# A change to a kernel

A Trainium2 kernel in Tile for eight cores. Each change is traced through the code before it is run; then its result is given, and at the end why.

## The inputs

From the reference program:

~~~python
D_MODEL = 2048
BATCH = 1
SEQ = 256
DEPTH = 1
CTX_LEN = 256
GRID_W = 64
Q_BLOCK = 128
ROPE_THETA = 10000.0
NORM_EPS = 1e-6
MLA_HEADS = 8
MLA_Q_LORA = 768
MLA_KV_LORA = 512
MLA_NOPE = 128
MLA_ROPE = 64
MLA_V = 128
GQA_HEADS = 8
GQA_KV_HEADS = 2
GQA_HEAD_DIM = 128
D_FF = 5632
CONV_W = 3
N_BRANCH = 2
KV_COLS = MLA_KV_LORA + MLA_ROPE + 2 * GQA_KV_HEADS * GQA_HEAD_DIM
Q_COLS = MLA_Q_LORA + GQA_HEADS * GQA_HEAD_DIM
GATE_COLS = N_BRANCH * D_MODEL
IN_COLS = KV_COLS + Q_COLS + GATE_COLS
KV_SPLITS = [MLA_KV_LORA, MLA_KV_LORA + MLA_ROPE, MLA_KV_LORA + MLA_ROPE + GQA_KV_HEADS * GQA_HEAD_DIM]
kernel_name = "hybrid_mla_gqa_convffn_dit_prefix"
_drawn_inputs = setup_float32
def setup_float32(seed: int = 0) -> dict:
    key = jax.random.key(0)
    ks = jax.random.split(key, 24)
    f32 = jnp.float32
    def nrm(k, shape, scale):
        return jax.random.normal(k, shape, f32) * scale
    def gain(k, shape):
        return 1.0 + 0.01 * jax.random.normal(k, shape, f32)
    L, D = DEPTH, D_MODEL
    return {
        "x": nrm(ks[0], (BATCH, SEQ, D), 1.0),
        "c": nrm(ks[1], (BATCH, D), 1.0),
        "ctx": nrm(ks[2], (BATCH, CTX_LEN, D), 1.0),
        "c_ctx": nrm(ks[3], (D,), 0.5),
        "w_ada": nrm(ks[4], (L, D, 6 * D), 0.5 * D ** -0.5),
        "b_ada": nrm(ks[5], (L, 6 * D), 0.01),
        "norm1_g": gain(ks[6], (L, D)),
        "w_in": nrm(ks[7], (L, D, IN_COLS), D ** -0.5),
        "mla_q_norm_g": gain(ks[8], (L, MLA_Q_LORA)),
        "w_q_up": nrm(ks[9], (L, MLA_Q_LORA, MLA_HEADS * (MLA_NOPE + MLA_ROPE)), MLA_Q_LORA ** -0.5),
        "mla_kv_norm_g": gain(ks[10], (L, MLA_KV_LORA)),
        "w_kv_up": nrm(ks[11], (L, MLA_KV_LORA, MLA_HEADS * (MLA_NOPE + MLA_V)), MLA_KV_LORA ** -0.5),
        "gqa_q_norm_g": gain(ks[12], (L, GQA_HEAD_DIM)),
        "gqa_k_norm_g": gain(ks[13], (L, GQA_HEAD_DIM)),
        "w_br_a": nrm(ks[14], (L, MLA_HEADS * MLA_V, D), (MLA_HEADS * MLA_V) ** -0.5),
        "w_br_b": nrm(ks[15], (L, GQA_HEADS * GQA_HEAD_DIM, D), (GQA_HEADS * GQA_HEAD_DIM) ** -0.5),
        "w_out": nrm(ks[16], (L, D, D), D ** -0.5),
        "norm2_g": gain(ks[17], (L, D)),
        "w_up": nrm(ks[18], (L, D, 2 * D_FF), D ** -0.5),
        "conv_w": nrm(ks[19], (L, CONV_W, 2 * D_FF), CONV_W ** -0.5),
        "conv_b": nrm(ks[20], (L, 2 * D_FF), 0.01),
        "w_down": nrm(ks[21], (L, D_FF, D), D_FF ** -0.5),
        "final_norm_g": gain(ks[22], (D,)),
    }
def setup_float32(seed=0):
    import zlib
    import numpy as np
    out = dict(_drawn_inputs(seed))
    spreads = {}
    factors = {'ctx': 4.397,
     'c_ctx': 3.467,
     'b_ada': 6.384,
     'norm1_g': 8.0,
     'mla_q_norm_g': 8.0,
     'w_q_up': 4.285,
     'mla_kv_norm_g': 8.0,
     'gqa_q_norm_g': 8.0,
     'gqa_k_norm_g': 8.0,
     'norm2_g': 8.0,
     'conv_b': 8.0,
     'final_norm_g': 5.664}
    for name, (base, spread) in spreads.items():
        noise = np.random.default_rng([zlib.crc32(name.encode()), seed]).standard_normal(out[name].shape)
        drawn = base * np.exp(spread * noise) if base else spread * noise
        out[name] = __import__('jax').numpy.asarray(drawn.astype(out[name].dtype))
    for name, factor in factors.items():
        out[name] = (out[name] * factor).astype(out[name].dtype)
    return out
def setup_inputs():
    return {k: jnp.asarray(v).astype(jnp.bfloat16) for k, v in setup_float32(0).items()}
~~~

## The kernel

This version passes the check below. Parts that the changes do not touch are left out, as marked.

~~~python
import numpy as np
import ml_dtypes
import concourse.bass as bass
import concourse.tile as tile
from concourse import mybir
F32 = mybir.dt.float32
BF = mybir.dt.bfloat16
H = mybir.dt.float16
I32 = mybir.dt.int32
ACT = mybir.ActivationFunctionType
ALU = mybir.AluOpType
AX = mybir.AxisListType
P = 128
EPS = 1e-6
RG = [list(range(8))]
def input_shard_spec():
    m = ("core_a", "core_b", "hbm")
    return {
        "ctx": (None, m, None),
        "c": (None, m),
        "c_ctx": (m,),
        "w_ada": (None, m, None),
# ... lines 23 to 30 left out
def _tables():
    t = np.arange(256)
    row, col = (t // 64).astype(np.float32), (t % 64).astype(np.float32)
    def cs(rot):
# ... lines 35 to 37 left out
        C = np.zeros((rot, 256), np.float32)
        S = np.zeros((rot, 256), np.float32)
        R = np.zeros((rot, rot), np.float32)
# ... lines 41 to 45 left out
                S[sl] = np.sin(ang)
            for i in range(q):
                R[a * 2 * q + i, a * 2 * q + q + i] = -1.0
                R[a * 2 * q + q + i, a * 2 * q + i] = 1.0
        return C, S, R
    Ca, Sa, Ra = cs(64)
    Cb, Sb, Rb = cs(128)
    def factors(C):
        rot = C.shape[0]
        A, B = np.ones((rot, 4), np.float32), np.ones((rot, 64), np.float32)
        A[:rot // 2], B[rot // 2:] = C[:rot // 2, ::64], C[rot // 2:, :64]
        return np.concatenate([A, B], 1)
    fa, ga, fb, gb = factors(Ca), factors(Sa), factors(Cb), factors(Sb)
    c2 = np.concatenate([fb, gb, np.concatenate([fa, ga], 0), np.concatenate([fa, fa], 0), np.concatenate([ga, ga], 0)], 1)
    return c2.astype(np.float16)
def kernel(tc, ins, outs):
    nc = tc.nc
    out = outs[0]
    c2d = nc.inline_tensor(_tables(), name="const_b")
    sy, ve, sc, pe, gp = nc.sync, nc.vector, nc.scalar, nc.tensor, nc.gpsimd
    r_sc = sc.partition_id()
    r_pe = pe.partition_id()
    r_ve = ve.partition_id()
    r_gp = gp.partition_id()
    from contextlib import ExitStack
    with ExitStack() as es:
        es.enter_context(tc.manual_schedule(engines={mybir.EngineType.SP, mybir.EngineType.PE, mybir.EngineType.Activation,
                                                       mybir.EngineType.Pool}))
        sb = es.enter_context(tc.tile_pool(name="sb", bufs=1))
        ps = es.enter_context(tc.tile_pool(name="ps", bufs=1, space=bass.MemoryType.PSUM))
        wk = es.enter_context(tc.tile_pool(name="wk", bufs=2))
        def T(shape, dt, name, tag=None):
            return sb.tile(shape, dt, name=name, tag=tag or name)
        def mm_bank(name="mmb"):
            return ps.tile([P, 512], F32, name=name, tag="mm", bufs=6)
        def tr_bank(dt, n, name="trb"):
            return ps.tile([P, n], dt, name=name, tag="tr", bufs=2)
        G1 = T([P, 8272], H, "G1")
        G2 = T([P, 6240], H, "G2")
        G3 = T([P, 4160], H, "G3")
        g_ada1 = T([P, 8, 64], H, "g_ada1")
        g_ada2 = T([P, 512], H, "g_ada2")
        def blk(G, lo, n):
            return G[:, lo:lo + 8 * n].rearrange("p (r f) -> p r f", r=8)
        g_xn = [blk(G1, 4096 * i, 512) for i in range(2)]
        g_y0, g_yp = [blk(G1, 0, 128), blk(G1, 1024, 128)], [blk(G1, 2048, 128), blk(G1, 3072, 64), blk(G1, 3584, 64)]
        g_f0, g_fp = [blk(G1, 4096, 128), blk(G1, 5120, 130)], [blk(G1, 6176, 128), blk(G1, 7200, 64), blk(G1, 7712, 70)]
        g_u = blk(G2, 0, 520)
        g_c = blk(G2, 4160, 260)
        g_m = [blk(G2, 2048 * i, 256) for i in range(2)]
        g_o = [blk(G3, 2048 * i, 256) for i in range(2)]
        g_x1 = [blk(G3, 0, 256), blk(G3, 2048, 260)]
        g_a2, g_a5, g_ag = blk(g_ada2, 0, 16), blk(g_ada2, 128, 32), blk(g_ada2, 384, 16)
        def dep(ins_, after):
            for a in after:
                tc.add_manual_dep(ins_.ins, a.ins.name, mybir.DependencyInfo(mybir.DependencyClass.Sync, mybir.DependencyReason.DATA),
                                  reason="queue order")
        held = {}
        def load(dst, src, after=(), eng=None):
            i = (eng or sy).dma_start(out=dst, in_=src)
            dep(i, list(after))
            return i
        c1 = T([P, 256], H, "c1")
        xr = T([P, 2, 512], BF, "xr")
        load(xr[:, 0, :], ins["x"][0, bass.ds(r_sc * 32, 32), :].rearrange("t (q f) -> (t q) f", q=4), eng=sc)
        sc.preload_act_table_set("natural_log_exp_and_others")
        cc_ = T([P, 2, 2], BF, "cc")
        wada_d = ins["w_ada"][0].rearrange("(p j) c -> p j c", j=2)
        adaw = []
        for ch in range(6):
            adaw.append(T([P, 2, 2048], BF, "adaw%d" % ch, tag=["A1", "A0"][ch]) if ch < 2 else None)
        def load_ada(ch, after=(), h=None):
            if adaw[ch] is None:
                adaw[ch] = T([P, 2, 2048], BF, "adaw%d" % ch, tag=["A1", "A0", "A2", "A3", "big5", "wg1"][ch])
            o, n = (0, 2048) if h is None else h if isinstance(h, tuple) else (h * 1024, 1024)
            return load(adaw[ch][:, :, o:o + n], wada_d[:, :, ch * 2048 + o:ch * 2048 + o + n], after)
        load_ada(1, (), (0, 1024))
        load(xr[:, 1, :], ins["ctx"][0].rearrange("t (q f) -> (t q) f", q=4))
        load(cc_[:, 0, :], ins["c"][0].rearrange("(p j) -> p j", j=2))
        load(cc_[:, 1, :], ins["c_ctx"][:].rearrange("(p j) -> p j", j=2))
        load_ada(1, (), (1024, 1024))
        load_ada(0)
        ident, ones = c1[:, 0:128], c1[:, 128:256]
        idb = T([P, P], BF, "idb")
        id32 = T([P, P], F32, "id32")
        blk32 = T([P, P], F32, "blk32")
        ve.memset(ident, 0.0)
        ve.memset(blk32[:], 1.0)
        ve.memset(ones, 1.0)
        gp.affine_select(out=ident, in_=ident, compare_op=ALU.not_equal, fill=1.0, base=0, pattern=[[-1, P]], channel_multiplier=1)
        b4 = blk32[:].rearrange("p (a b) -> p a b", b=4)
        gp.affine_select(out=b4, in_=b4, compare_op=ALU.is_ge, fill=0.0, base=0, pattern=[[-4, 32], [0, 4]], channel_multiplier=1)
        gp.affine_select(out=b4, in_=b4, compare_op=ALU.is_ge, fill=0.0, base=3, pattern=[[4, 32], [0, 4]], channel_multiplier=-1)
        ve.tensor_copy(idb[:], ident)
        ve.tensor_copy(id32[:], ident)
        v1 = T([112, P], BF, "v1")
        load(v1[0:96, :], ins["b_ada"][0].rearrange("(b p) -> b p", p=P))
# ... lines 143 to 159 left out
        es.enter_context(nc.allow_low_precision(reason="fp16 activations"))
        cm = tc.collective(replica_groups=RG, sems=24, shared_outs=[G1[:], G2[:], G3[:], g_ada1[:], g_ada2[:]])
        cc = es.enter_context(cm)
        sems = list(cc.sems)
        def gather(dst, src, i, a2a=False):
            kw = dict(rearrange="R p S f -> S p R f") if a2a else dict(repeat="R p f -> S p R f")
            if src.dtype == H:
                src, d32 = src.bitcast(F32), dst.bitcast(F32)
            else:
                d32 = dst
            inc = cc.remote_dma_broadcast_einops(d32, src, remote_sem=sems[i], **kw)
            cc.wait_inc(sems[i], inc, acquire=[dst])
        epst = T([P, 3], F32, "epst")
        for i, f in enumerate((1.0, 128.0, 192.0)):
            ve.memset(epst[:, i:i + 1], EPS * f)
        def rsqrt(dst, src, scale, kind=0):
            f = (1.0, 128.0, 192.0)[kind]
            sc.activation(dst, src, ACT.Ln, bias=epst[:, kind:kind + 1], scale=scale * f)
            sc.activation(dst, dst, ACT.Exp, scale=-0.5)
        def warm(n, rhs=None):
            pw = ps.tile([P, 512], F32, name="pw", tag="tr", bufs=2)
            for _ in range(n):
                pe.matmul(pw[:, 0:256], ident, c1[:, 0:256] if rhs is None else rhs, start=True, stop=True)
        rot = T([P, 3, 128], H, "rot")
        idg = ident.rearrange("p (a h q) -> p a h q", a=2, h=2)
        idk = c1[0:64, 0:64].rearrange("p (a h q) -> p a h q", a=2, h=2)
        og = rot[:, 0].rearrange("p (a h q) -> p a h q", a=2, h=2)
# ... lines 187 to 201 left out
        for v in (0, 1):
            sq = wk.tile([P, 512], H, name="sqx", tag="pp")
# ... lines 204 to 207 left out
        pss_ = tr_bank(F32, 512, "pss_")
        pe.matmul(pss_[:, 0:2], blk32[:], ss[:], start=True, stop=True)
        rsqrt(rs[:], pss_[:, 0:2], 1.0 / 2048)
        for v in range(2):
            ve.tensor_scalar_mul(dg[:, v, :], ident, rs[:, v:v + 1])
        for v in range(2):
            pxv = mm_bank("pxv")
            for b in range(4):
                pe.matmul(pxv[:, b * 128:(b + 1) * 128], xr[:, v, b * 128:(b + 1) * 128], dg[:, v, :], start=True, stop=True)
            px.append(pxv)
        for h in range(2):
            for v in range(2):
                o = xnt[:, h * 512:(h + 1) * 512].rearrange("p (q b v t) -> p v q b t", q=2, b=4, v=2)[:, v]
                i = px[v][:].rearrange("p (b t q) -> p q b t", b=4, q=4)[:, 2 * h:2 * h + 2]
                for q in range(2):
                    if v == 0:
                        ve.tensor_copy(o[:, q], i[:, q])
                    else:
                        sc.activation(o[:, q], i[:, q], ACT.Copy)
            if h == 0:
                gather(g_xn[0], xnt[:, 0:512], 0)
        sc.activation(ce[:], ccf, ACT.Exp, scale=-1.0)
        ve.tensor_scalar_add(ce[:], ce[:], 1.0)
# ... lines 231 to 235 left out
        ve.tensor_tensor(sct[:, :, 2:4].rearrange("p j v -> p v j"), cf[:], sct[:, :, 0:2].rearrange("p j v -> p v j"), ALU.subtract)
        pa = mm_bank("pa")
        for ch in (1, 0):
            for b in range(16):
# ... lines 240 to 246 left out
        ve.tensor_tensor(ada1[:].rearrange("p (b v) -> p b v", v=2), ada1f[:].rearrange("p (b v) -> p b v", v=2), pav[:, :, 1], ALU.add)
        gather(g_ada1[:], ada1[:], 2)
        gather(g_xn[1], xnt[:, 512:1024], 1)
        v1t = T([P, 112], F32, "v1t")
        pv = tr_bank(BF, 1024, "pv")
# ... lines 252 to 258 left out
        def vcol(n, i=0, k=1):
            w, o = voff[n]
            return vt[w][:, o + i:o + i + k]
# ... lines 262 to 266 left out
        load(c2[:], c2d[:])
        def expand(src, name):
            t = T([P, 256], H, name)
            gp.tensor_tensor(t[:].rearrange("p (r c) -> p r c", r=4), src[:, 0:4].unsqueeze(2).to_broadcast([P, 4, 64]),
                             src[:, 4:68].unsqueeze(1).to_broadcast([P, 4, 64]), ALU.mult)
            return t[:]
        load(wu[2][:], win[:, :, bass.ds(r_sp * 128 + 1856, 128)])
        vl = T([11, 4, P], BF, "vl")
        vn = T([18, P], BF, "vn")
        def load_vecs():
            a0 = r_sp * 704
            for m0, c0, n, w in ((0, 0, 5, 128), (6, 5632, 5, 128), (5, 640, 1, 64), (5, 5632 + 640, 1, 64)):
                p0 = 64 if c0 == 5632 + 640 else 0
                load(vl[m0:m0 + n, 0:3, p0:p0 + w], ins["conv_w"][0][:, bass.ds(a0 + c0, n * w)].rearrange("k (b p) -> b k p", p=w))
                load(vl[m0:m0 + n, 3, p0:p0 + w], ins["conv_b"][0][bass.ds(a0 + c0, n * w)].rearrange("(b p) -> b p", p=w))
            load(vn[0:16, :], ins["norm2_g"][0].rearrange("(b p) -> b p", p=P))
            load(vn[16:18, :], ins["final_norm_g"][:].rearrange("(b p) -> b p", p=P))
# ... lines 284 to 292 left out
        for j in range(16):
            gx = g_xn[j // 8].rearrange("p r (j v t) -> p j v r t", j=8, v=2)[:, j % 8]
            for v in (0, 1):
                o = z[:, j, 0:256] if v == 1 else z[:, j, 256:512]
                o = o.rearrange("p (r t) -> p r t", r=8)
                if v == 1 and j in (4, 7, 10, 13):
                    gp.tensor_scalar(o, gx[:, v], am[:, v, j:j + 1], am[:, v, 16 + j:17 + j], ALU.mult, ALU.add)
                elif v == 0 or j in (2, 14):
# ... lines 301 to 306 left out
        def stats(pstile, dstbuf):
            sq = wk.tile([P, 256], H, name="sq", tag="sq")
            sc.activation(sq[:], pstile[:, 0:256], ACT.Square)
            pt = tr_bank(F32, 512, "pst")
            for t in range(2):
                pe.matmul(pt[:, t:t + 1], sq[:, t * 128:(t + 1) * 128], ones[:, 0:1], start=True, stop=True)
            return ve.tensor_copy(dstbuf, pt[:, 0:2])
        ug = T([P, 3], F32, "ug")
        ve.tensor_copy(ug[:, 0:2], v2t[:, bass.ds(ve.snap((r_ve // 2) * 2 + voff["mla_kv_norm_g"][1]), 2)])
        ve.tensor_copy(ug[:, 2:3], v2t[:, bass.ds(ve.snap(r_ve + voff["mla_q_norm_g"][1]), 1)])
        su = T([P, 520], H, "su01")
        pus = [mm_bank("pu") for _ in range(2)]
        for j in range(16):
            for i in range(2):
                pe.matmul(pus[i][:, 0:256], wu[0][:, j, i * 128:(i + 1) * 128], z[:, j, bass.ds(half, 256)], start=j == 0, stop=j == 15)
        pc = mm_bank("pc")
        for j in range(16):
            if j == 2:
                for i in range(2):
                    ve.tensor_scalar_mul(su[:, i * 256:(i + 1) * 256], pus[i][:, 0:256], ug[:, i:i + 1])
                    done_u = stats(pus[i], su[:, 512 + 4 * i:516 + 4 * i].bitcast(F32))
                gather(g_u, su[:], 3)
            pe.matmul(pc[:, 0:256], wu[1][:, j, :], z[:, j, bass.ds(lat6, 256)], start=j == 0, stop=j == 15)
        pq = mm_bank("pq")
        suc = T([P, 260], H, "suc")
        for j in range(16):
            if j == 6:
                ve.tensor_scalar_mul(suc[:, 0:256], pc[:, 0:256], ug[:, 2:3])
                done_c = stats(pc, suc[:, 256:260].bitcast(F32))
                gather(g_c, suc[:], 4)
            pe.matmul(pq[:, 0:256], wu[2][:, j, :], z[:, j, 256:512], start=j == 0, stop=j == 15)
        wkv = T([P, 4, 256], BF, "wkv")
# ... lines 339 to 342 left out
        wbr = [T([P, 8, 256], BF, "wbr%d" % b) for b in range(2)]
        def load_g(b, lo, hi, after=()):
            return load(wg[b][:, lo:hi], win[:, lo:hi, bass.ds(r_sp * 256 + 2880 + 2048 * b, 256)], after)
        def load_br(b, after=()):
            return load(wbr[b][:], ins[("w_br_a", "w_br_b")[b]][0].rearrange("(j p) c -> p j c", p=P), after)
# ... lines 348 to 350 left out
        def tap(k, m):
            return vlt[:, 16 * k + m:16 * k + m + 1]
        def load_mid(after):
            load(wo[:], ins["w_out"][0].rearrange("(j p) c -> p j c", p=P), [after])
            load_ada(2, (), 1)
# ... lines 356 to 372 left out
        pr = tr_bank(F32, 512, "pr")
        pe.matmul(pr[:, 0:256], rotg, qg[:], start=True, stop=True)
        qbr = T([P, 256], H, "qbr")
        tmp = wk.tile([P, 256], F32, name="ropet", tag="f32t", bufs=4)
# ... lines 377 to 389 left out
        prg = tr_bank(F32, 512, "prg")
        pe.matmul(prg[:, 0:256], rotg, g_u[:, 5, bass.ds(kvp, 256)], start=True, stop=True)
        ve.tensor_tensor(qbr[:], qbr[:], tmp[:], ALU.add)
        t1 = wk.tile([P, 256], F32, name="ropet", tag="f32t", bufs=4)
        t2 = wk.tile([P, 256], F32, name="ropeu", tag="f32u")
# ... lines 395 to 398 left out
        def bcast_rk(o, name):
            pb = mm_bank(name)
            for t in range(4):
                pe.matmul(pb[:, t * 128:(t + 1) * 128], rkh[:, o + t:o + t + 1].to_broadcast([P, P]), ident, start=True, stop=True)
            return pb
        so = T([P, 2, 256], H, "so")
        vraw = T([P, 2, 256], H, "vraw")
        tq, kC, kS = [expand(c2[:, 136 + 68 * i:204 + 68 * i], n) for i, n in enumerate(("tq", "kC", "kS"))]
        wqr = T([P, 6, 128], BF, "wqr")
        gp.tensor_copy(wqr[:, :, 0:64], wq[:, :, 128:192])
# ... lines 409 to 414 left out
        rkb = T([P, 512], F32, "rkb")
        sc.activation(rkb[:], pbg[:], ACT.Copy)
        rkvb = T([P, 512], F32, "rkvb", tag="rbc")
        sc.activation(rkvb[:], pbk[:], ACT.Copy)
        def ckv(i, h=None):
            s = g_u[:, 2 * (i // 2):2 * (i // 2) + 2, (i % 2) * 256:(i % 2) * 256 + 256]
            return s if h is None else s[:, h]
# ... lines 422 to 431 left out
        pe.matmul(prk[:, 0:256], rotk, g_c[0:64, 7, 0:256], start=True, stop=True)
        pk = mm_bank("pk")
        for i in range(4):
            pe.matmul(pk[:].rearrange("p (h t) -> p h t", h=2), wkv[:, i, 0:128], ckv(i), start=i == 0, stop=i == 3)
        def row_max(pss, rscale, qt, nm, cols=None):
            mx = wk.tile([P, 1], F32, name="mx", tag="mx" + nm)
            if cols is None:
                ve.tensor_reduce(mx[:], pss[:], AX.X, ALU.max)
            else:
                ve.tensor_tensor_reduce(pss[:], pss[:], cols, 1.0, -3.0e38, ALU.mult, ALU.max, mx[:])
            ve.scalar_tensor_tensor(mx[:], mx[:], -1.0, rscale[:, qt:qt + 1], ALU.mult, ALU.mult)
            return mx
        def expo(pss, rscale, qt, nm, mx):
            pp = wk.tile([P, 512], H, name="pp", tag="pp" if nm == "a" else "ppb")
            sm = wk.tile([P, 1], F32, name="sm", tag="sm" + nm)
            return pp, sm, sc.activation(pp[:], pss[:], ACT.Exp, bias=mx[:], scale=rscale[:, qt:qt + 1], accum_out=sm[:])
        def inv(sm, nm):
            ve.reciprocal(sm[:], sm[:])
            di = wk.tile([P, 128], H, name="di", tag="di" + nm)
            ve.tensor_scalar_mul(di[:], ident, sm[:])
            return di
        def turn_mm(pp, di):
            pt = mm_bank("ppt")
            for kt in range(4):
                pe.matmul(pt[:, kt * 128:(kt + 1) * 128], pp[:, kt * 128:(kt + 1) * 128], di[:], start=True, stop=True)
            return pt
        def turn_cp(pT, pt, qt, on_act):
            o, i = pT[:, :, qt * 128:(qt + 1) * 128], pt[:].rearrange("p (k q) -> p k q", k=4)
            if on_act:
                sc.activation(o, i, ACT.Copy)
            else:
                ve.tensor_copy(o, i)
        def av(vtl, pT, osl):
            po = mm_bank("po")
            for kt in range(4):
                mm = pe.matmul(po[:, 0:256], vtl[:, kt, :], pT[:, kt, :], start=kt == 0, stop=kt == 3)
            ve.tensor_copy(osl, po[:, 0:256])
            return mm
        kp = T([P, 512], H, "kp")
        sc.activation(kp[:, 0:256], pd[:, 0:256], ACT.Copy)
        mxb = [row_max(sb_[qt], qbs, qt, "b", rkb[:]) for qt in range(2)]
        eb = [expo(sb_[qt], qbs, qt, "b", mxb[qt]) for qt in range(2)]
# ... lines 474 to 479 left out
        t1 = wk.tile([P, 256], F32, name="ropet", tag="f32t", bufs=4)
        t2 = wk.tile([P, 256], F32, name="ropeu", tag="f32u")
# ... lines 482 to 485 left out
        ve.tensor_tensor(kp[:, 256:512], t1[:], t2[:], ALU.add)
        pqn = mm_bank("pqn")
        for i in range(6):
            pe.matmul(pqn[:, 0:256], wq[:, i, 0:128], g_c[:, i, 0:256], start=i == 0, stop=i == 5)
        pvt = tr_bank(H, 1024, "pvt")
        for t in range(4):
            pe.transpose(pvt[:, t * 128:(t + 1) * 128], vraw[:, t // 2, (t % 2) * 128:(t % 2) * 128 + 128], ident)
        pqr = mm_bank("pqr")
        for i in range(6):
            pe.matmul(pqr[:, 0:256], wqr[:, i, :], g_c[:, i, 0:256], start=i == 0, stop=i == 5)
        gates = T([P, 2, 2, 256], H, "gates")
        def gate_steps():
            for m in range(2):
                for b in (1, 0):
                    pg = tr_bank(F32, 512, "pg")
                    for j in range(16):
                        pe.matmul(pg[:, 0:256], wg[b][:, j, m * 128:(m + 1) * 128], z[:, j, 256:512], start=j == 0, stop=j == 15)
                        if j == 15:
                            sc.activation(gates[:, b, m, :], pg[:, 0:256], ACT.Tanh, scale=0.5)
                        yield
        gsteps = gate_steps()
        def gate_mm(n):
            for _ in range(n):
                next(gsteps)
        gate_mm(4)
        qn = T([P, 256], H, "qn")
        sc.activation(qn[:], pqn[:, 0:256], ACT.Copy)
        vb = T([P, 4, 128], H, "vb")
        sc.activation(vb[:], pvt[:, 0:512].rearrange("p (k q) -> p k q", k=4), ACT.Copy)
        dib = [inv(eb[0][1], "b")]
        qp = T([P, 256], H, "qp")
# ... lines 517 to 519 left out
        for qt in range(2):
            pss = mm_bank("pssa")
            for n, (qq, kk) in enumerate(((qn, kn), (qp, kp))):
                pe.matmul(pss[:], qq[:, qt * 128:(qt + 1) * 128], kk[:], start=n == 0, stop=n == 1)
            sa_.append(pss)
        ptb = [turn_mm(eb[qt][0], dib[qt]) for qt in range(2)]
        pvv = mm_bank("pvv")
        for t in range(4):
            for i in range(4):
# ... lines 529 to 532 left out
        turn_cp(pTb, ptb[0], 0, False)
        turn_cp(pTb, ptb[1], 1, True)
        dia = [inv(ea[0][1], "a")]
        va = T([P, 4, 128], H, "va")
        ve.tensor_tensor(va[:], pvv[:].rearrange("p (t d) -> p t d", t=4), rkv.unsqueeze(2).to_broadcast([P, 4, 128]), ALU.mult)
        dia.append(inv(ea[1][1], "a"))
        pTa = T([P, 4, 256], H, "pTa")
        gate_mm(4)
        turn_cp(pTa, turn_mm(ea[0][0], dia[0]), 0, True)
        gate_mm(4)
        turn_cp(pTa, turn_mm(ea[1][0], dia[1]), 1, True)
        av(vb, pTb, so[:, 1, :])
        gather(g_o[1], so[:, 1, :], 5)
        gate_mm(3)
        load_mid(av(va, pTa, so[:, 0, :]))
        gather(g_o[0], so[:, 0, :], 6)
        sc.preload_act_table_set("exp_and_others")
        gate_mm(17)
        sm_ = T([P, 2, 256], H, "smrg")
        def br(b, m):
            pb = mm_bank("pbr")
            for h in range(8):
                pe.matmul(pb[:, 0:256], wbr[b][:, h, m * 128:(m + 1) * 128], g_o[b][:, h, :], start=h == 0, stop=h == 7)
            return pb
        done_m = []
        for m in range(2):
# ... lines 559 to 562 left out
            tb = wk.tile([P, 256], F32, name="tb", tag="f32u")
            ve.scalar_tensor_tensor(tb[:], gates[:, 1, m, :], 1.0, pb[:, 0:256], ALU.add, ALU.mult)
            pb = br(0, m)
            ta = wk.tile([P, 256], F32, name="ta", tag="f32t", bufs=4)
            ve.scalar_tensor_tensor(ta[:], gates[:, 0, m, :], 1.0, pb[:, 0:256], ALU.add, ALU.mult)
            done_m.append(ve.tensor_tensor(sm_[:, m, :], ta[:], tb[:], ALU.add))
            gather(g_m[m], sm_[:, m, :], 9 + m)
            if m == 0:
                load(xd[:], ins["x"][0].rearrange("(t p) d -> p t d", p=P)[:, :, bass.ds(r_sp * 256, 256)], done_m)
                load_ada(3, (), 0)
                load_ada(3, (), 1)
            else:
                load_ada(4, done_m[1:])
        late = T([P, 4096], F32, "late", tag="z")
        xT = late[:, 3072:3584].rearrange("p (m t) -> p m t", m=2)
        ada2 = T([P, 64], H, "ada2")
        def ada_steps(ch, pa2):
            for b in range(16):
                for jj in range(2):
                    held["ctl"] = pe.matmul(pa2[:, b:b + 1], adaw[ch][:, jj, b * 128:(b + 1) * 128], sct[:, jj, 0:1], start=jj == 0, stop=jj == 1)
                    yield
        def ada_chunk(ch):
            pa2 = tr_bank(F32, 512, "pa2")
            for _ in ada_steps(ch, pa2):
                pass
            return ada_copy(ch, pa2)
        def ada_copy(ch, pa2):
            return ve.tensor_copy(ada2[:, (ch - 2) * 16:(ch - 1) * 16], pa2[:, 0:16])
# ... lines 591 to 594 left out
        r2 = ve.snap(r_ve * 2)
        def ada_sum(lo, hi, g):
            ve.tensor_reduce(m2[:, lo:hi], g.rearrange("p r c -> p c r"), AX.X, ALU.add)
            ve.tensor_tensor(m2[:, lo:hi], m2[:, lo:hi], v1t[:, 32 + lo:32 + hi], ALU.add)
        ada_chunk(2)
        gather(g_a2, ada2[:, 0:16], 7)
        wupd = ins["w_up"][0].rearrange("(j p) c -> p j c", p=P)
        jorder = [2 * i for i in range(8)] + [2 * i + 1 for i in range(8)]
        wup = [T([P, 4, 1408], BF, "wup%d" % q, tag="A%d" % q) for q in range(4)]
        def rows(q):
            return slice(jorder[4 * q], jorder[4 * q + 3] + 1, 2)
        def load_a(q, after=(), h=None):
            o, n = (0, 4) if h is None else (2 * h, 2)
            r = slice(jorder[4 * q + o], jorder[4 * q + o + n - 1] + 1, 2)
            return load(wup[q][:, o:o + n, 0:704], wupd[:, r, bass.ds(r_sp * 704, 704)], after)
        def load_b(q, after=()):
            load(wup[q][:, :, 704:768], wupd[:, rows(q), bass.ds(r_sp * 704 + 5632 + 640, 64)], after)
            return load(wup[q][:, :, 768:1408], wupd[:, rows(q), bass.ds(r_sp * 704 + 5632, 640)])
        x1 = late[:, 2560:3072].rearrange("p (m t) -> p m t", m=2)
        sx = [T([P, 256], H, "sx0"), T([P, 260], H, "sx1")]
        sqx = []
        fgc = T([P, 2], BF, "fgc")
        def late_vectors():
# ... lines 618 to 628 left out
            ve.tensor_copy(fgc[:], pv[:, 80:82])
        po = [mm_bank("pwo") for m in range(2)]
        for jj in range(2):
            if jj == 1:
                late_vectors()
            for m in range(2):
                for R in range(8):
                    pe.matmul(po[m][:, 0:256], wo[:, 2 * R + jj, m * 128:(m + 1) * 128], g_m[jj][:, R, :],
                              start=R + jj == 0, stop=R == 7 and jj == 1)
        ada_sum(0, 16, g_a2)
        ve.tensor_scalar_mul(g12[:, 0, :], m2[:, 0:16][:, bass.ds(r2, 2)], 0.5)
        for m in range(2):
            ve.scalar_tensor_tensor(x1[:, m, :], po[m][:, 0:256], g12[:, 0, m:m + 1], xT[:, m, :], ALU.mult, ALU.add)
            sq = wk.tile([P, 256], H, name="sq", tag="sq")
# ... lines 643 to 645 left out
            if m == 0:
                gather(g_x1[0], sx[0][:], 11)
        ada_chunk(3)
        pt = tr_bank(F32, 512, "pts")
# ... lines 650 to 652 left out
        done_x = ve.tensor_copy(sx[1][:, 256:260].bitcast(F32), pt[:, 0:2])
        gather(g_x1[1], sx[1][:], 12)
        x1n = late[:, 3072:3584].rearrange("p (t d) -> p t d", t=2)
        pxn = mm_bank("pxn")
        for t in range(2):
            for m in range(2):
                pe.transpose(pxn[:, t * 256 + m * 128:t * 256 + m * 128 + 128], x1[:, m, t * 128:(t + 1) * 128], id32[:])
        sc.activation(x1n, pxn[:].rearrange("p (t d) -> p t d", t=2), ACT.Copy)
        pfg = mm_bank("pfg")
        for t in range(2):
            pe.matmul(pfg[:, t * 128:(t + 1) * 128], fgc[:, t:t + 1].to_broadcast([P, P]), idb[:], start=True, stop=True)
        fgb = late[:, 2048:2304]
        sc.activation(fgb, pfg[:, 0:256], ACT.Copy)
        ada_chunk(4)
        done_a = held["ctl"]
        gather(g_a5, ada2[:, 16:48], 8)
        warm(14)
        load_a(0, [done_a], 0)
# ... lines 671 to 689 left out
        sc.activation(r2h[:], r2n[:], ACT.Exp, scale=-0.5)
        pb2 = mm_bank("pb2")
        for t in range(2):
            pe.matmul(pb2[:, t * 128:(t + 1) * 128], r2h[:, t:t + 1].to_broadcast([P, P]), ident, start=True, stop=True)
        ada_sum(16, 48, g_a5)
        ve.scalar_tensor_tensor(a2[:], m2[:, 32:48], 1.0, vcol("norm2_g", 0, 16), ALU.add, ALU.mult)
# ... lines 696 to 698 left out
        def shift(n):
            j = jorder[n]
            if n == 1:
                ve.tensor_scalar(z2[:, j, :], zts[n][:], a2[:, j:j + 1], sh2[:, j:j + 1], ALU.mult, ALU.add)
            else:
                sc.activation(z2[:, j, :], zts[n][:], ACT.Identity, bias=sh2[:, j:j + 1], scale=a2[:, j:j + 1])
        for n, j in enumerate(jorder):
            zts.append(wk.tile([P, 256], F32, name="zt", tag="f32t", bufs=4))
# ... lines 707 to 709 left out
        def conv_a(m, pu):
            t1 = wk.tile([P, 256], F32, name="cv", tag="f32t", bufs=4)
            o = t1[:]
            c = [tap(k, m) for k in range(4)]
            sc.activation(o, pu[:, 0:256], ACT.Identity, bias=c[3], scale=c[1])
            ve.scalar_tensor_tensor(o[:, 1:256], pu[:, 0:255], c[0], o[:, 1:256], ALU.mult, ALU.add)
            ve.scalar_tensor_tensor(o[:, 0:255], pu[:, 1:256], c[2], o[:, 0:255], ALU.mult, ALU.add)
            return o
        def conv_b(m, o):
            if m <= 5:
                a = late[:, m * 256:m * 256 + 256]
                n = 128 if m < 5 else 64
                sc.activation(a[0:n, :], o[0:n, :], ACT.Tanh, scale=0.5)
                ve.scalar_tensor_tensor(a[0:n, :], a[0:n, :], 1.0, o[0:n, :], ALU.add, ALU.mult)
                abuf[m] = a
                if m == 5:
                    b = wk.tile([64, 256], F32, name="cvb", tag="cvb", bufs=1)
                    sc.activation(b[:], o[64:128, :], ACT.Copy)
                    ve.tensor_tensor(hT[0:64, 5, :], a[0:64, :], b[:], ALU.mult)
            else:
                (ve if m == 10 else gp).tensor_tensor(hT[:, m - 6, :], abuf[m - 6], o, ALU.mult)
        sc.preload_act_table_set("exp_and_others")
        banks = {}
        def up(ms, n0, n1):
            for n in range(n0, n1):
                for m in ms:
                    if m not in banks:
                        banks[m] = tr_bank(F32, 512, "pup") if m in (6, 7) else mm_bank("pup")
                    pe.matmul(banks[m][:, 0:256], wup[n // 4][:, n % 4, m * 128:(m + 1) * 128], z2[:, jorder[n], :], start=n == 0, stop=n == 15)
        up(range(5), 0, 16)
        up(range(5, 8), 0, 8)
        up([8], 0, 8)
        up(range(5, 9), 8, 12)
        up(range(5, 8), 12, 16)
        up([8], 12, 16)
        up([9], 0, 16)
        up([10], 0, 16)
        prev_o = None
        for m in range(11):
            o = conv_a(m, banks[m])
            if m > 0:
                conv_b(m - 1, prev_o)
            prev_o = o
        conv_b(10, prev_o)
        syb = T([P, 2, 2048], H, "syb", tag="big5")
        ks = (5, 0, 1, 2, 3, 4)
        def down(o, k, cols, tt):
            pe.matmul(o, hT[:, k, tt * 128:(tt + 1) * 128], cols(wdt[k]), start=k == ks[0], stop=k == ks[-1])
        def quarter(c, lo=0, hi=8):
            return lambda w: w.rearrange("p (d q f) -> p q d f", d=8, q=4)[:, c, lo:hi]
        sy0 = [syb[:, 0, h * 1024:(h + 1) * 1024].rearrange("p (d f) -> p d f", d=8) for h in range(2)]
        py = [mm_bank("py") for c in range(4)]
        for k in ks[:4]:
            for c in range(4):
                down(py[c][:], k, quarter(c), 0)
        for c in range(4):
            for k in ks[4:]:
                down(py[c][:], k, quarter(c), 0)
            dst, src = sy0[c // 2][:, :, (c % 2) * 64:(c % 2) * 64 + 64], py[c][:].rearrange("p (d f) -> p d f", d=8)
            if c % 2:
                ve.tensor_copy(dst, src)
                gather(g_y0[c // 2], sy0[c // 2], (13, 23)[c // 2], a2a=True)
            else:
                sc.activation(dst, src, ACT.Copy)
        ada_chunk(5)
        gather(g_ag, ada2[:, 48:64], 17)
        sc.preload_act_table_set("natural_log_exp_and_others")
        syp = [syb[:, 1, o:o + n].rearrange("p (d f) -> p d f", d=8) for o, n in ((0, 1024), (1024, 512), (1536, 512))]
        g2b = late[:, 2304:2560]
        sf0 = [late[:, o:o + n].bitcast(H) for o, n in ((3584, 64), (3648, 65))]
        sfp = [late[:, o:o + n].bitcast(H) for o, n in ((3714, 64), (3778, 32), (3810, 35))]
        x2 = late[:, 2560:3072].rearrange("p (t d) -> p t d", t=2)
        y0 = late[:, 1536:1792]
        y4 = late[:, 0:512].bitcast(H).rearrange("p (r f) -> p r f", r=4)
        y2 = late[:, 512:768].bitcast(H).rearrange("p (r f) -> p r f", r=2)
        g2h = T([P, 2], H, "g2h")
        for h in range(2):
            w = slice(h * 128, h * 128 + 128)
            ve.tensor_tensor(y4[:, :, w], g_y0[h][:, 0:4], g_y0[h][:, 4:8], ALU.add)
            ve.tensor_tensor(y2[:, :, w], y4[:, 0:2, w], y4[:, 2:4, w], ALU.add)
            ve.tensor_tensor(y0[:, w], y2[:, 0, w], y2[:, 1, w], ALU.add)
            if h == 0:
                ada_sum(48, 64, g_ag)
                ve.tensor_scalar_mul(g2h[:], m2[:, 48:64][:, bass.ds(r2, 2)], 0.5)
        def square(tt, lo, hi, acc):
            sq = wk.tile([P, 256], H, name="sq", tag="sq")
            sc.activation(sq[:, lo:hi], x2[:, tt, lo:hi], ACT.Square, accum_out=acc.bitcast(F32))
        for c in range(4):
            p1 = mm_bank("py")
            if c < 3:
                for n, k in enumerate(ks):
                    if c == 1 and n == 5:
                        pg2 = mm_bank("pg2")
                        for t in range(2):
                            pe.matmul(pg2[:, t * 128:(t + 1) * 128], g2h[:, t:t + 1].to_broadcast([P, P]), ident, start=True, stop=True)
                        sc.activation(g2b, pg2[:, 0:256], ACT.Copy)
                    down(p1[:], k, quarter(c), 1)
                dst = syp[0][:, :, c * 64:(c + 1) * 64] if c < 2 else syp[1]
                src = p1[:].rearrange("p (d f) -> p d f", d=8)
                sc.activation(dst, src, ACT.Copy)
                if c == 1:
                    gather(g_yp[0], syp[0], 14, a2a=True)
                if c == 2:
                    hs = ((0, 128), (128, 256))
                    for lo, hi in hs:
                        ve.tensor_tensor(x2[:, 0, lo:hi], y0[:, lo:hi], g2b[:, lo:hi], ALU.mult)
                    for lo, hi in hs:
                        ve.tensor_tensor(x2[:, 0, lo:hi], x2[:, 0, lo:hi], x1n[:, 0, lo:hi], ALU.add)
                    for h, (lo, hi) in enumerate(hs):
                        ve.tensor_tensor(sf0[h][:, 0:128], x2[:, 0, lo:hi], fgb[:, lo:hi], ALU.mult)
                    gather(g_f0[0], sf0[0], 15)
                    gather(g_yp[1], syp[1], 18, a2a=True)
                    square(0, 0, 256, sf0[1][:, 128:130])
                    gather(g_f0[1], sf0[1], 22)
            else:
                for i, (lo, hi) in enumerate(((0, 4), (4, 6), (6, 8))):
                    p = p1 if i == 0 else mm_bank("py")
                    n = (hi - lo) * 64
                    for k in ks:
                        down(p[:, 0:n], k, quarter(c, lo, hi), 1)
                    dst, src = syp[2][:, lo:hi], p[:, 0:n].rearrange("p (d f) -> p d f", f=64)
                    if i == 1:
                        sc.activation(dst, src, ACT.Copy)
                    else:
                        ve.tensor_copy(dst, src)
                gather(g_yp[2], syp[2], 19, a2a=True)
        ofb = T([P, 2, 2048], BF, "ofb", tag="wg1")
        def row_scale(g):
            rf = wk.tile([P, 1], F32, name="rf", tag="rf")
            ve.tensor_reduce(rf[:], g, AX.XY, ALU.add)
            return rf
        def store(tt, lo, hi, rf, pieces, on_act=()):
            of = ofb[:, tt].rearrange("p (r d) -> p r d", r=8)
            c0 = 0
            for n, (g, w) in enumerate(pieces):
                if n in on_act:
                    sc.activation(of[:, lo:hi, c0:c0 + w], g[:, lo:hi, 0:w], ACT.Copy, scale=rf[:])
                else:
                    ve.tensor_scalar_mul(of[:, lo:hi, c0:c0 + w], g[:, lo:hi, 0:w], rf[:])
                c0 += w
            sy.dma_start(out=out[0, tt * 128:(tt + 1) * 128, lo * 256:hi * 256], in_=ofb[:, tt, lo * 256:hi * 256])
        cuts = (0, 128, 192, 256)
        pzs = []
        def collect(i):
            pzs.append(mm_bank("pz"))
            for R in range(8):
                pe.matmul(pzs[i][:, 0:cuts[i + 1] - cuts[i]], ident, g_yp[i][:, R, :], start=R == 0, stop=R == 7)
        def res(i, step):
            lo, hi = cuts[i], cuts[i + 1]
            o = x2[:, 1, lo:hi]
            if step == 0:
                ve.tensor_tensor(o, pzs[i][:, 0:hi - lo], g2b[:, lo:hi], ALU.mult)
            elif step == 1:
                ve.tensor_tensor(o, o, x1n[:, 1, lo:hi], ALU.add)
                square(1, lo, hi, sfp[2][:, 64 + 2 * i:66 + 2 * i])
            else:
                ve.tensor_tensor(sfp[i][:, 0:hi - lo], o, fgb[:, lo:hi], ALU.mult)
                gather(g_fp[i], sfp[i], (16, 20, 21)[i])
        collect(0)
        warm(4)
        collect(1)
        collect(2)
        p0 = ((g_f0[0], 128), (g_f0[1], 128))
        for i, step in ((0, 0), (0, 1), (0, 2), (1, 0), (3, 0), (1, 1), (1, 2), (2, 0), (2, 1), (2, 2), (3, 1)):
            if i < 3:
                res(i, step)
            elif step == 0:
                rf0 = row_scale(g_f0[1][:, :, 128:130].bitcast(F32))
                rsqrt(rf0[:], rf0[:], 1.0 / 2048)
            else:
                store(0, 0, 4, rf0, p0, (0, ))
        store(0, 4, 8, rf0, p0)
        rf1 = row_scale(g_fp[2][:, :, 64:70].bitcast(F32))
        rsqrt(rf1[:], rf1[:], 1.0 / 2048)
        p1 = [(g_fp[i], cuts[i + 1] - cuts[i]) for i in range(3)]
        for lo in range(0, 8, 2):
            store(1, lo, lo + 2, rf1, p1, (1, ))
~~~

## The check

Each version is built for the chip and then run in the instruction-level simulator with its race detector on. The run must end, and the outputs must be finite and agree with the reference within bounds. A version can fail by a data race, a semaphore race, a deadlock, NaN or inf, wrong values, a read of memory that it has not written, or a refusal by the build. The simulator fills memory that was never written with NaN and refuses most reads of bytes that still belong to an earlier tile. Tile gives a tile its slot at its first write; tiles of one tag take their slots in the order in which the code first writes them, while other ready work may be reordered; a deadlock over slots is found when the kernel is built. The race detector takes semaphore waits and drains, with what follows from them, as order. Queue order serves between TensorE's matmuls and transposes, except in the row-tile case below; on another engine it does not order a compute instruction's write after an earlier compute instruction's read, whatever the distance. It also counts as data races, when nothing orders them, two engines on one PSUM bank and 32-partition quadrant, reads included; two matmuls from different row tiles of one tiling mode into one bank and quadrant; and two Pool instructions in which different Q7 cores both read or both write the same 16 partitions, the cores being counted from each operand's start partition. A wait on an engine's compute instruction covers its earlier compute instructions. Most reads of SBUF or PSUM bytes last written under another tensor's name are refused, padding included.

## Change 1, to the kernel above

~~~diff
--- before.py
+++ after.py
@@ -88,8 +88,8 @@
         def blk(G, lo, n):
             return G[:, lo:lo + 8 * n].rearrange("p (r f) -> p r f", r=8)
         g_xn = [blk(G1, 4096 * i, 512) for i in range(2)]
-        g_y0, g_yp = [blk(G1, 0, 128), blk(G1, 1024, 128)], [blk(G1, 2048, 128), blk(G1, 3072, 64), blk(G1, 3584, 64)]
-        g_f0, g_fp = [blk(G1, 4096, 128), blk(G1, 5120, 130)], [blk(G1, 6176, 128), blk(G1, 7200, 64), blk(G1, 7712, 70)]
+        g_y0, g_yp = [blk(G1, 0, 128), blk(G1, 1024, 128)], [blk(G1, 2048, 128), blk(G1, 3072, 96), blk(G1, 3840, 32)]
+        g_f0, g_fp = [blk(G1, 4096, 128), blk(G1, 5120, 130)], [blk(G1, 6176, 128), blk(G1, 7200, 96), blk(G1, 7968, 38)]
         g_u = blk(G2, 0, 520)
         g_c = blk(G2, 4160, 260)
         g_m = [blk(G2, 2048 * i, 256) for i in range(2)]
@@ -755,8 +755,8 @@
         ks = (5, 0, 1, 2, 3, 4)
         def down(o, k, cols, tt):
             pe.matmul(o, hT[:, k, tt * 128:(tt + 1) * 128], cols(wdt[k]), start=k == ks[0], stop=k == ks[-1])
-        def quarter(c, lo=0, hi=8):
-            return lambda w: w.rearrange("p (d q f) -> p q d f", d=8, q=4)[:, c, lo:hi]
+        def quarter(c):
+            return lambda w: w.rearrange("p (d q f) -> p q d f", d=8, q=4)[:, c]
         sy0 = [syb[:, 0, h * 1024:(h + 1) * 1024].rearrange("p (d f) -> p d f", d=8) for h in range(2)]
         py = [mm_bank("py") for c in range(4)]
         for k in ks[:4]:
@@ -774,10 +774,10 @@
         ada_chunk(5)
         gather(g_ag, ada2[:, 48:64], 17)
         sc.preload_act_table_set("natural_log_exp_and_others")
-        syp = [syb[:, 1, o:o + n].rearrange("p (d f) -> p d f", d=8) for o, n in ((0, 1024), (1024, 512), (1536, 512))]
+        syp = [syb[:, 1, o:o + n].rearrange("p (d f) -> p d f", d=8) for o, n in ((0, 1024), (1024, 768), (1792, 256))]
         g2b = late[:, 2304:2560]
         sf0 = [late[:, o:o + n].bitcast(H) for o, n in ((3584, 64), (3648, 65))]
-        sfp = [late[:, o:o + n].bitcast(H) for o, n in ((3714, 64), (3778, 32), (3810, 35))]
+        sfp = [late[:, o:o + n].bitcast(H) for o, n in ((3714, 64), (3778, 48), (3826, 19))]
         x2 = late[:, 2560:3072].rearrange("p (t d) -> p t d", t=2)
         y0 = late[:, 1536:1792]
         y4 = late[:, 0:512].bitcast(H).rearrange("p (r f) -> p r f", r=4)
@@ -794,45 +794,39 @@
         def square(tt, lo, hi, acc):
             sq = wk.tile([P, 256], H, name="sq", tag="sq")
             sc.activation(sq[:, lo:hi], x2[:, tt, lo:hi], ACT.Square, accum_out=acc.bitcast(F32))
-        for c in range(4):
-            p1 = mm_bank("py")
-            if c < 3:
-                for n, k in enumerate(ks):
-                    if c == 1 and n == 5:
-                        pg2 = mm_bank("pg2")
-                        for t in range(2):
-                            pe.matmul(pg2[:, t * 128:(t + 1) * 128], g2h[:, t:t + 1].to_broadcast([P, P]), ident, start=True, stop=True)
-                        sc.activation(g2b, pg2[:, 0:256], ACT.Copy)
-                    down(p1[:], k, quarter(c), 1)
-                dst = syp[0][:, :, c * 64:(c + 1) * 64] if c < 2 else syp[1]
-                src = p1[:].rearrange("p (d f) -> p d f", d=8)
+        def columns(lo, hi, d0=0, d1=8):
+            return lambda w: w.rearrange("p (d f) -> p d f", d=8)[:, d0:d1, lo:hi]
+        parts = ((0, 0, 64, 0, 8), (0, 64, 128, 0, 8), (1, 128, 224, 0, 4), (1, 128, 224, 4, 8), (2, 224, 256, 0, 4), (2, 224, 256, 4, 8))
+        for c, (i, lo, hi, d0, d1) in enumerate(parts):
+            p = mm_bank("py")
+            m = (hi - lo) * (d1 - d0)
+            for n, k in enumerate(ks):
+                if c == 1 and n == 5:
+                    pg2 = mm_bank("pg2")
+                    for t in range(2):
+                        pe.matmul(pg2[:, t * 128:(t + 1) * 128], g2h[:, t:t + 1].to_broadcast([P, P]), ident, start=True, stop=True)
+                    sc.activation(g2b, pg2[:, 0:256], ACT.Copy)
+                down(p[:, 0:m], k, columns(lo, hi, d0, d1), 1)
+            o = (0, 128, 224)[i]
+            dst, src = syp[i][:, d0:d1, lo - o:hi - o], p[:, 0:m].rearrange("p (d f) -> p d f", f=hi - lo)
+            if c in (0, 1, 2, 4):
                 sc.activation(dst, src, ACT.Copy)
-                if c == 1:
-                    gather(g_yp[0], syp[0], 14, a2a=True)
-                if c == 2:
-                    hs = ((0, 128), (128, 256))
-                    for lo, hi in hs:
-                        ve.tensor_tensor(x2[:, 0, lo:hi], y0[:, lo:hi], g2b[:, lo:hi], ALU.mult)
-                    for lo, hi in hs:
-                        ve.tensor_tensor(x2[:, 0, lo:hi], x2[:, 0, lo:hi], x1n[:, 0, lo:hi], ALU.add)
-                    for h, (lo, hi) in enumerate(hs):
-                        ve.tensor_tensor(sf0[h][:, 0:128], x2[:, 0, lo:hi], fgb[:, lo:hi], ALU.mult)
-                    gather(g_f0[0], sf0[0], 15)
-                    gather(g_yp[1], syp[1], 18, a2a=True)
-                    square(0, 0, 256, sf0[1][:, 128:130])
-                    gather(g_f0[1], sf0[1], 22)
-            else:
-                for i, (lo, hi) in enumerate(((0, 4), (4, 6), (6, 8))):
-                    p = p1 if i == 0 else mm_bank("py")
-                    n = (hi - lo) * 64
-                    for k in ks:
-                        down(p[:, 0:n], k, quarter(c, lo, hi), 1)
-                    dst, src = syp[2][:, lo:hi], p[:, 0:n].rearrange("p (d f) -> p d f", f=64)
-                    if i == 1:
-                        sc.activation(dst, src, ACT.Copy)
-                    else:
-                        ve.tensor_copy(dst, src)
-                gather(g_yp[2], syp[2], 19, a2a=True)
+            if c == 2:
+                hs = ((0, 128), (128, 256))
+                for lo, hi in hs:
+                    ve.tensor_tensor(x2[:, 0, lo:hi], y0[:, lo:hi], g2b[:, lo:hi], ALU.mult)
+                for lo, hi in hs:
+                    ve.tensor_tensor(x2[:, 0, lo:hi], x2[:, 0, lo:hi], x1n[:, 0, lo:hi], ALU.add)
+                for h, (lo, hi) in enumerate(hs):
+                    ve.tensor_tensor(sf0[h][:, 0:128], x2[:, 0, lo:hi], fgb[:, lo:hi], ALU.mult)
+                gather(g_f0[0], sf0[0], 15)
+            if c in (3, 5):
+                ve.tensor_copy(dst, src)
+            if c in (1, 3, 5):
+                gather(g_yp[i], syp[i], (14, 18, 19)[i], a2a=True)
+            if c == 3:
+                square(0, 0, 256, sf0[1][:, 128:130])
+                gather(g_f0[1], sf0[1], 22)
         ofb = T([P, 2, 2048], BF, "ofb", tag="wg1")
         def row_scale(g):
             rf = wk.tile([P, 1], F32, name="rf", tag="rf")
@@ -848,7 +842,7 @@
                     ve.tensor_scalar_mul(of[:, lo:hi, c0:c0 + w], g[:, lo:hi, 0:w], rf[:])
                 c0 += w
             sy.dma_start(out=out[0, tt * 128:(tt + 1) * 128, lo * 256:hi * 256], in_=ofb[:, tt, lo * 256:hi * 256])
-        cuts = (0, 128, 192, 256)
+        cuts = (0, 128, 224, 256)
         pzs = []
         def collect(i):
             pzs.append(mm_bank("pz"))
@@ -861,7 +855,7 @@
                 ve.tensor_tensor(o, pzs[i][:, 0:hi - lo], g2b[:, lo:hi], ALU.mult)
             elif step == 1:
                 ve.tensor_tensor(o, o, x1n[:, 1, lo:hi], ALU.add)
-                square(1, lo, hi, sfp[2][:, 64 + 2 * i:66 + 2 * i])
+                square(1, lo, hi, sfp[2][:, 32 + 2 * i:34 + 2 * i])
             else:
                 ve.tensor_tensor(sfp[i][:, 0:hi - lo], o, fgb[:, lo:hi], ALU.mult)
                 gather(g_fp[i], sfp[i], (16, 20, 21)[i])
@@ -879,8 +873,8 @@
             else:
                 store(0, 0, 4, rf0, p0, (0, ))
         store(0, 4, 8, rf0, p0)
-        rf1 = row_scale(g_fp[2][:, :, 64:70].bitcast(F32))
+        rf1 = row_scale(g_fp[2][:, :, 32:38].bitcast(F32))
         rsqrt(rf1[:], rf1[:], 1.0 / 2048)
         p1 = [(g_fp[i], cuts[i + 1] - cuts[i]) for i in range(3)]
-        for lo in range(0, 8, 2):
-            store(1, lo, lo + 2, rf1, p1, (1, ))
+        for lo, hi in ((0, 2), (2, 5), (5, 8)):
+            store(1, lo, hi, rf1, p1, (1, ))
~~~

### Trace

1. Hunks in order.
   - Gather views in G1: `g_yp[1]`/`g_yp[2]` become 96 and 32 wide at 3072 and 3840; `g_fp[1]`/`g_fp[2]` become 96 and 38 wide at 7200 and 7968.
   - `quarter` loses `lo, hi`.
   - `syp` is cut at 1024, 768 and 256 elements, and `sfp` at words 64, 48 and 19.
   - The second-half down loop becomes six parts with `columns`. It touches tag "mm", `syp`, `x2`, `sf0` and semaphores 14, 15, 18, 19 and 22.
   - `cuts` becomes (0, 128, 224, 256).
   - `square` offsets become `32 + 2 * i`, and the `row_scale` slice becomes 32:38.
   - The final stores go from four to three.

2. G1 extents, with G1 `[P, 8272]`. `blk(G1, 3072, 96)` ends at 3072+768 = 3840, and `blk(G1, 3840, 32)` ends at 4096, where `g_f0[0]` starts. `g_f0[1]` is 5120+1040 = 6160. `g_fp[0]` is 6176 to 7200, `g_fp[1]` runs to 7200+768 = 7968, and `g_fp[2]` ends at 7968+304 = 8272. There is no overlap, and the last view ends exactly at the tile's end.

3. Does `bitcast(F32)` in `gather` still work? The H offsets 3072, 3840, 7200 and 7968 are even, and the widths 96, 32 and 38 are even, giving 48, 16 and 19 words. Row steps are whole words, so each start is a multiple of 4 bytes, which the Trainium skill's SBUF page asks of an fp32 operand.

4. Could the moved views meet an earlier reader of the same G1 bytes? Earlier contents there are `g_xn[0]` (0 to 4096) and `g_xn[1]` (4096 to 8192). The old `yp` and `fp` views together covered 2048 to 4096 and 6176 to 8272, and the new ones cover the same two spans. A remote `yp` write is issued only after its sender has used this core's later gathers: `g_m` feeds `po`, then `g_x1`, then `z2` and `hT`. `sm_` needs `gates`, whose matmuls read `z`, and z is written from `g_xn`. The `g_u` and attention products read the other half of z and also precede `g_m`. The chain is therefore unchanged and covers the whole of both spans.

5. `syp`: 1024+768 = 1792, and 1792+256 = 2048, the row length of `syb[:, 1]`. With d=8 the widths are 128, 96 and 32, matching `g_yp`. `sfp`: 3714+64 = 3778, 3778+48 = 3826, 3826+19 = 3845, the same end as before. `sf0[1]` ends at 3713, and `x1n` stops at 3584. `late` has 4096 words.

6. `quarter` without bounds: the first-half calls are `quarter(c)`, and `[:, c]` gives `[p, 8, 64]`, 512 columns. The later calls with bounds are gone from the new loop, and no omitted lines follow the definition.

7. New loop by hand.
   - c=0: part (0, 0, 64, 0, 8), m = 512. Source columns are d*256+0..63, the old quarter 0. dst is `syp[0][:, 0:8, 0:64]`, copied by ACT.
   - c=1: columns 64..127, dst 64:128, then gather 14.
   - c=2: (1, 128, 224, 0, 4), m = 96*4 = 384. dst is `syp[1][:, 0:4, 0:96]`, and src is `p[:, 0:384]` as `[P, 4, 96]`.
   - c=3: d 4..8, m = 384, DVE copy, gather 18.
   - c=4: (2, 224, 256, 0, 4), m = 128, dst `syp[2][:, 0:4, 0:32]`, ACT.
   - c=5: d 4..8, DVE, gather 19.

   Every (d, f) pair is covered once: 64+64+96+32 = 256. The largest output is 512 fp32, one bank.

8. Do the loop variables get clobbered? `for lo, hi in hs` runs at c=2, after `dst`, `src` and the matmuls have used `lo, hi`, and the next trip rebinds them. `i` is not touched inside, because that enumerate uses `h`; gather at c=3 therefore uses i=1, semaphore 18. `columns` closes over its own arguments. `collect`, `res` and `store` bind their own names.

9. Accumulation: for each part `start` holds at k=5 and `stop` at k=4. Part 1's group is open while `pg2` is written with `start=True`. The Trainium skill's PSUM page warns that such a start clears bits over the whole bank; `pg2` is a separate `mm_bank`, and two live tiles do not share a bank, so that group's sum stands. Parts 2 and 3 likewise use separate tiles, so ACT reading part 2 and DVE reading part 3 do not meet on a bank.

10. Slots of tag "mm", six buffers, counted from the four `py`: parts 0 and 1 are the fifth and sixth, `pg2` the seventh, parts 2 to 5 the eighth to eleventh, and the three `pz` the twelfth to fourteenth. The old loop also made seven tiles between `py` and `pz`. In turn, 7 to 10 need the `py` copies, 11 needs part 0's copy, 12 pg2's, 13 part 1's, and 14 part 2's. Part 3's DVE copy is not required for any of these.

11. Can the queues form a cycle? ACT order is part 0, g2b, part 1, part 2, `square(0, ...)`, part 4. The square waits for DVE's `x2[:, 0]`, which needs `y0`, `g2b` and `x1n`. `y0` depends on gathers 13 and 23, sent before this loop. DVE's part 3 copy may fall behind those x2 operations, but they wait for nothing later on PE. Part 4's copy behind the square only delays gather 19. No cycle appears.

12. Gather order was 14, 15, 18, 22, 19 and is the same now: 14 at c=1, 15 at c=2, 18 and 22 at c=3, 19 at c=5. Each semaphore index is still used once. Gather 18 now has two producers, ACT for `syp[1][:, 0:4]` and DVE for 4:8; both are written before the gather's call, so Tile's dependency on `src` covers each. Gather 22 follows the square that fills `sf0[1][:, 128:130]`.

13. Tail: `collect(1)` writes `pzs[1][:, 0:96]` from `g_yp[1][:, R, :]`, 96 wide; `collect(2)` uses 32. `res(1, 2)` fills `sfp[1][:, 0:96]`, all of it. `sfp[2]` gets 0:32 from DVE and 32:34, 34:36 and 36:38 from the three squares, all called before gather 21 at (2, 2). That is 38 elements with no unwritten byte. DVE ends at word 16 of the slice, where the accumulators begin.

14. `g_fp[2][:, :, 32:38].bitcast(F32)` is `[P, 8, 3]`, start element 8000, row step 19 words. It sums 24 partial squares, as before, scaled by 1/2048. `p1` pieces have widths 128, 96 and 32, and `c0` reaches 256. Piece 2 is read only at 0:32, so the statistics are not mistaken for data.

15. Stores (0, 2), (2, 5), (5, 8) cover blocks 0 to 7 once. Output columns are `lo * 256` to `hi * 256`, matching `ofb`. ACT writes piece 1 and DVE pieces 0 and 2 at disjoint columns. The DMA source covers only its own blocks.

16. Smaller remote runs: `syp[2]` sends 64 bytes per row and destination. The Trainium skill treats transfers below 512 B as slower, and `g_a2` already carries 32-byte rows, so size alone gives no fault.

17. Weighing: no fault was found in extents, slots, order or widths. The riskiest new access is the `g_fp[2]` statistics slice at 32:38, closed by `square(1, lo, hi, sfp[2][:, 32 + 2 * i:34 + 2 * i])` preceding `gather(g_fp[i], sfp[i], ...)` at i=2. The forecast is a pass.

Verdict before the run: it passes the check (chance of passing: 92 in 100).

### Result

The version passed the check.

## Why change 1 passed

A near version failed with a data race:

~~~text
concourse.bass_interp.WorkerRaceCondition: Worker process crashed during simulation: 1 (exit code 1), 2 (exit code 1), 3 (exit code 1), 4 (exit code 1), 5 (exit code 1), 6 (exit code 1), 7 (exit code 1), 8 (exit code 1)
Worker 1 raised bass_rust.RaceCondition: Multi-core race on G1_113: prior op issued by core 1, current op issued by core 1 (detected on core 0)
WRITE(G1_113) without proper synchronization with prior op WRITE(G1_113) that updates collective_15_88 to 8, but this WRITE only waited on collective_15_88 >= 0.
[cut]
~~~

From that version to this one:

~~~diff
--- before.py
+++ after.py
@@ -821,5 +821,4 @@
                     ve.tensor_tensor(sf0[h][:, 0:128], x2[:, 0, lo:hi], fgb[:, lo:hi], ALU.mult)
                 gather(g_f0[0], sf0[0], 15)
-                gather(g_f0[0], sf0[0], 15)
             if c in (3, 5):
                 ve.tensor_copy(dst, src)
~~~

One place where this rewrite could break is `g_f0[0]`. The new loop writes out its send again, inside `if c == 2:` as before, and a push to other cores is ordered by little. In the passing version, `gather(g_f0[0], sf0[0], 15)` stands once, so each sender writes its slice of that view once and index 15 serves one transfer.

The near version repeated that line, and this is the only difference. Both calls push the same source to the same bytes of G1. The message shows one WRITE(G1_113) after another, both issued by core 1 and detected on core 0. The later one waited only for `collective_15_88 >= 0`, while the earlier updates that semaphore to 8. The name likely corresponds to `sems[15]`.

What decides it: `cc.wait_inc` declares a count of this core's own semaphore, and this core's later accesses to `dst` wait for it. That count does not show that this core's first push has landed on the other cores, so nothing there places the second push after the first. The message shows that.

The resized views add no second writer: `g_yp` keeps 2048 to 4096 and `g_fp` 6176 to 8272. The older `g_xn` writes there precede them through the later exchanges that each sender must consume first. The duplicated send on a chip is not run.

The trace in hindsight. The forecast was right. Step 12 decided it: it lists the sends as 14, 15, 18, 22, 19 and states "Each semaphore index is still used once". The printed gathers bear this out: indices 0 to 23 each occur once. Steps 2 and 4 close the rest of G1, by extents and by the chain of earlier exchanges. Step 17 names the statistics slice as the riskiest access; the near version failed elsewhere, at a line that step 12 had covered. The result shows that neither the slots of step 10 nor the queues of step 11 deadlock in the build and simulator. The chain in step 4 passes through some left-out lines, such as those that read `g_x1`. One sentence of step 4 is false as written: the `pq` matmuls read `z[:, j, 256:512]`, the same half as the gates, and the `g_u` matmuls take a half chosen by `half` at run time. The order that step 4 argues for does not rest on which half is read.

To carry over. When a loop that sends to other cores is rewritten, count the sends to each destination view and semaphore index: `cc.wait_inc` on the sender does not show that its first send to the same bytes has landed on the other cores.
